# A change to a kernel

A Trainium2 kernel in raw Bass. Each change is traced through the code before it is run; then its result is given, and at the end why.

## The inputs

From the reference program:

~~~python
D_MODEL = 1024
BATCH = 1
SEQ = 256
DEPTH = 1
CHUNK = 64
PLE_DIM = 256
HEAD_DIM = 64
SWA_HEADS = 8
SWA_KV_HEADS = 2
SWA_GROUP = SWA_HEADS // SWA_KV_HEADS
WINDOW = 128
SWA_BLOCK = WINDOW
FOX_HEADS = 8
FOX_BLOCK = 128
D_FF = 4 * D_MODEL
N_BRANCH = 2
RMS_EPS = 1e-6
SWA_Q = SWA_HEADS * HEAD_DIM
SWA_KV = SWA_KV_HEADS * HEAD_DIM
FOX_W = FOX_HEADS * HEAD_DIM
GATE_W = N_BRANCH * D_MODEL
SPLIT_POINTS = tuple(np.cumsum([SWA_Q, SWA_KV, SWA_KV, FOX_W, FOX_W, FOX_W, FOX_HEADS]).tolist())
D_IN = SPLIT_POINTS[-1] + GATE_W
N_HEADS_A = 8
HEAD_DIM_A = 64
ROT_DIM = HEAD_DIM_A // 4
ROPE_THETA = 500000.0
N_HEADS_IDX = 8
HEAD_DIM_IDX = 64
TOPK_MAX = 256
Q_BLOCK = 128
N_HEADS_R = 4
HEAD_DIM_RK = 128
HEAD_DIM_RV = 256
RET_CHUNK = 128
RET_THETA = 10000.0
D_FF_2 = 2816
NORM_EPS = 1e-6
NEG = -1e30
D_IN_2 = sum(SPLIT_SIZES)
_drawn_inputs = setup_inputs
def setup_inputs(seed=0):
    out = dict(first_inputs(seed))
    for name, value in second_inputs(seed + 1).items():
        if name != "x":
            out[name + "_2"] = value
    return out
def setup_inputs(seed=0):
    import zlib
    import numpy as np
    out = dict(_drawn_inputs(seed))
    spreads = {}
    factors = {'g_mix': 6.805,
     'swa_sinks': 8.0,
     'g_mlp': 3.138,
     'g_ple': 132.809,
     'g_final': 2.716,
     'b_ada_2': 4.975,
     'norm1_w_2': 8.0,
     'gn_w_2': 8.0,
     'norm2_w_2': 8.0,
     'final_norm_w_2': 24.104}
    for name, (base, spread) in spreads.items():
        noise = np.random.default_rng([zlib.crc32(name.encode()), seed]).standard_normal(out[name].shape)
        drawn = base * np.exp(spread * noise) if base else spread * noise
        out[name] = __import__('jax').numpy.asarray(drawn.astype(out[name].dtype))
    for name, factor in factors.items():
        out[name] = (out[name] * factor).astype(out[name].dtype)
    return out
~~~

## The kernel

This version passes the check below. Parts that the changes do not touch are left out, as marked.

~~~python
from contextlib import ExitStack
import numpy as np
import concourse.bass as bass
from concourse import mybir
P = 128
F32 = mybir.dt.float32
F32R = mybir.dt.float32r
BF16 = mybir.dt.bfloat16
ALU = mybir.AluOpType
ACT = mybir.ActivationFunctionType
AX = mybir.AxisListType
SEQ = 256
# ... lines 13 to 36 left out
V_GMIX, V_GMLP, V_GPLE, V_NORM1, V_NORM2, V_GN, V_BADA, V_C = 0, 8, 16, 24, 32, 40, 48, 96
V_ROWS = 104
# ... lines 39 to 41 left out
C_UPPER = C_CAUSAL + KEYS
# ... lines 43 to 48 left out
def constants():
# ... lines 50 to 52 left out
    for t, (k0, k1) in enumerate(TILE_KEYS):
# ... lines 54 to 62 left out
        ang = np.arange(SEQ, dtype=np.float32)[:, None] * inv[None, :]
        h = dim // 2
        for t in range(TILES):
            c[:, c0 + t * h:c0 + (t + 1) * h] = np.cos(ang[t * P:(t + 1) * P])
            c[:, s0 + t * h:s0 + (t + 1) * h] = np.sin(ang[t * P:(t + 1) * P])
    decay = np.zeros((P, R_HEADS, KEYS), np.float64)
    for h in range(R_HEADS):
        log_g = np.log(1.0 - 2.0 ** (-5.0 - h))
        i0 = np.arange(SEQ)[None, :] - q
        decay[:, h, :SEQ] = np.where(i0 >= 0, np.exp(log_g * np.maximum(i0, 0)), 0.0)
        i1 = np.arange(P)[None, :] - q
        decay[:, h, SEQ:] = np.where(i1 >= 0, np.exp(log_g * np.maximum(i1, 0)), 0.0)
    decay = (decay * R_DK ** -0.5).astype(np.float32).reshape(P, R_HEADS * KEYS)
# ... lines 76 to 81 stand in the diff
    "ada_rows_in": "the modulation's rows, 128 columns a partition", "stored": "parts of the output written",
    "hi_done": "ACT: units' upper halves", "lo_done": "DVE: units' lower halves, the raw slot is free",
    "units_used": "PE: units' products done, the split slot is free", "last_first_tile": "PE: first tile of rows of a stage's last unit",
    "vec_T": "PE: vectors as columns", "vec_done": "ACT: their copies", "ones": "DVE: ones", "zeros": "DVE: zeros under the one-row table",
    "lf_zero": "DVE: zeros under the forget logs", "tables": "DVE: float32r tables", "nsink": "DVE: minus the sinks",
    "neg_half": "Pool: exponent -1/2", "pads_zero": "Pool: zeros beside the heads' keys and values", "dve_chain": "DVE: results that its next instruction reads",
    "wt_done": "PE: banks transposed", "wt_hi": "ACT: their upper halves", "wt_lo": "DVE: their lower halves, the bank is free",
    "affine": "DVE: modulated contraction tiles", "affine_lo": "DVE: lower halves of modulated pairs",
    "squares": "ACT: sums of squares", "ms_done": "DVE: mean squares", "rstd_done": "Pool: rstd", "rstd_id": "DVE: diag(rstd), a tile of rows each",
    "half_done": "DVE: rstd / 2", "nr8_done": "DVE: -rstd / 8", "h_done": "DVE: quarters of the residual",
    "hg_done": "DVE: quarters of residual * g_final", "y_ready": "DVE: the blocks' outputs (2, then 4)",
    "evac": "ACT: chunks out of their banks", "roped": "DVE: chunks rotated", "natT_bank": "PE: banks of transposed q, k",
    "natT_copied": "DVE: chunks of transposed q, k copied",
    "f_logit": "DVE: logits", "f_act": "ACT: steps of ln(1 + exp(-|f|))", "log_f": "DVE: log of the gates",
    "cum_done": "PE: cumulative sums", "cum_hi": "ACT: their upper halves", "cum_lo": "DVE: their lower halves",
    "scores_done": "PE: minus scores", "rmin_done": "DVE: row minima", "exp_done": "ACT: exponentials", "probs_done": "DVE: probabilities",
    "pt_done": "PE: probabilities transposed", "pt_copied": "ACT: their copy", "pv_done": "PE: heads' outputs",
    "aT_hi": "ACT: pairs of heads, upper halves", "aT_lo": "DVE: pairs of heads, lower halves",
    "index_done": "PE: index heads' products", "index_relu": "ACT: their relu", "index_sum": "DVE: heads added", "selected": "DVE: mask of the selected keys",
    "kq_done": "PE: keys by queries", "decayed": "DVE: times the decay", "av_done": "PE: heads' outputs", "gvar": "DVE: variance + eps",
    "grstd": "Pool: rstd of the group norm", "gshift": "DVE: -mean * rstd", "og_done": "ACT: normed heads", "y_gated": "DVE: gated heads' tiles",
    "gr_done": "DVE: silu gates' tiles", "gn_half": "DVE: group norm's weight / 2",
    "gated": "DVE: branches times their gates", "mixed_done": "DVE: merged halves' tiles",
    "hid_minor": "ACT: copies of the minor products of hidden units", "hid_sums": "DVE: hidden units out of their banks", "relu": "ACT: relu tiles", "squared": "ACT: squared tiles", "first_bank": "PE: first of the two banks of a chunk of hidden units", "hid_hi": "ACT: upper halves",
    "hid_lo": "DVE: lower halves", "pT_done": "PE: p transposed", "pT_hi": "ACT: upper half", "pT_lo": "DVE: lower half",
    "pp0_done": "ACT: bank 0 of p's projection copied", "pg_exp": "ACT: tanh of the embedding's gate",
    "c_tanh": "ACT: tanh(c / 2)", "silu_now": "DVE: this tile's silu(c)", "ada_used": "DVE: pieces of w_ada summed",
    "gate_bias_added": "Pool: gates' bias", "ada_hi": "ACT: sums' upper halves", "ada_lo": "DVE: sums' lower halves",
    "ada_rows": "PE: a norm's shift and scale summed over the partitions", "ada_rows_out": "ACT: their copy", "ada_cols": "PE: as columns",
    "mod_1": "DVE: columns of the first norm", "mod_2": "DVE: columns of the second norm", "gate_sum": "PE: gates' rows", "gate_b": "ACT: their copies",
    "ffn_minor": "ACT: copies of the minor products of a chunk's gate and up part", "ffn_sums": "DVE: a chunk's gate (odd counts) and up part (even) out of their banks", "ffn_tanh": "ACT: tanh(gate / 2)", "ffn_silu": "DVE: twice silu", "ffn_hid": "DVE: twice the hidden units",     "ffn_hi": "ACT: upper halves", "ffn_lo": "DVE: lower halves", "ffn_out": "PE: the output's banks",
# ... lines 113 to 130 left out
def build(nc, x, p, g_mix, w_in, b_forget, swa_sinks, w_br_swa, w_br_fox, w_mix_out, g_mlp, w_ff1, w_ff2,
# ... lines 132 to 143 left out
        for kp in range(4):
# ... lines 145 to 147 left out
        for half in range(2):
# ... lines 149 to 151 left out
    for half, kp in SQUARE:
        st.add([(0, 512, pair(w_mix_out[0], kp, 512 * half, 512))])
    U_FF = len(st.slot)
    for kp in range(4):
# ... lines 156 to 159 left out
        for kp in range(4):
            st.add([(0, 512, pair(ff1, kp, 512 * j, 512))])
        for kk in range(4):
            st.add([(0, 512, wide(ff2, 4 * (j - 1) + kk))])
    U_FFE = len(st.slot)
    for kk in range(4):
        st.add([(0, 512, wide(ff2, 4 * (FF_CHUNKS - 1) + kk))])
    U_PP = len(st.slot)
    for kk in range(2):
        st.add([(0, 512, wide(w_ple_proj[0], kk))])
    U_PG = len(st.slot)
    for half in range(2):
        for kp in range(4):
# ... lines 173 to 176 left out
        for kp in range(4):
            st.add([(0, n, pair(w_in_2, kp, c, n))])
    U_BR2 = len(st.slot)
    for half in range(2):
        for kp in range(2):
            st.add([(0, 512, pair(w_attn_proj_2, kp, 512 * half, 512))])
    U_RP = len(st.slot)
    for half in range(2):
        for kp in range(4):
            st.add([(0, 512, pair(w_ret_proj_2, kp, 512 * half, 512))])
    U_WO = len(st.slot)
    for half, kp in SQUARE:
# ... lines 189 to 208 left out
    with ExitStack() as ctx:
# ... lines 210 to 212 left out
        def sem(name):
            return sems[name]
# ... lines 215 to 218 left out
        xT_hi, xT_lo = xT[:, :, 0, :], xT[:, :, 1, :]
# ... lines 220 to 230 left out
        ones_r = sb("ones_r", [P, P], F32R)
        vrows = sb("vrows", [P, P])
        vec = sb("vec", [P, V_ROWS])
# ... lines 234 to 250 left out
        upper = cst[:, C_UPPER:C_UPPER + P]
# ... lines 252 to 336 left out
        GATE_BANKS = (4, 5, 7, 6)
        B = ctx.enter_context(nc.psum_tensor("B", [P, 8, 512], F32))
        landed = [ctx.enter_context(nc.semaphore(f"landed{i}")) for i in range(RAW)]
        hi_done, lo_done, units_used = sem("hi_done"), sem("lo_done"), sem("units_used")
# ... lines 341 to 344 left out
        def _(sp):
            def load(u):
                prev = st.previous(u)
                if prev is not None:
                    sp.wait_ge(lo_done, prev + 1)
# ... lines 350 to 355 left out
            for kk, name in enumerate((sem("first_in"), landed[0])):
# ... lines 357 to 369 left out
            with sp.Fori(1, FF_CHUNKS) as j:
                for r in range(8):
                    sp.wait_ge(lo_done, j * 8 + (U_FFL + r - RAW - 7))
# ... lines 373 to 379 left out
            with sp.Fori(0, (FN_CHUNKS - 1) // 2) as i:
                for q in range(12):
                    u = U_FNL + q
                    j0, e = 1 + q // 6, q % 6
                    sp.wait_ge(lo_done, i * 12 + (u - FFN_RAW + 1))
# ... lines 385 to 458 left out
        def _(act):
            done = [0]
            def split_hi(u, n, landed_at, used_at):
# ... lines 462 to 464 left out
                nc.scalar.activation(w_hi[:, u % SPLIT, :, 0:n], raw[:, st.slot[u], :, 0:n], ACT.Copy).then_inc(hi_done, 1)
            def split_to(u_last):
                for u in range(done[0], u_last + 1):
                    split_hi(u, spans(u), st.landed[u], u - SPLIT + 1 if u >= SPLIT else None)
                done[0] = max(done[0], u_last + 1)
            wt = [0]
            def wide_hi(banks, dst, kt0, scale=None, bias=None):
                for i, b in enumerate(banks):
                    act.wait_ge(sem("wt_done"), wt[0] + 1)
                    for kk in range(2):
                        kt = kt0 + 2 * i + kk
                        src = B[:, b, kk * SEQ:(kk + 1) * SEQ]
                        if scale is None:
                            if kk == 0:
                                last = nc.scalar.activation(dst[:, kt:kt + 2, :], B[:, b, :].rearrange("p (k n) -> p k n", k=2), ACT.Copy)
                        elif bias is None:
                            last = nc.scalar.activation(dst[:, kt, :], src, ACT.Copy, scale=vec[:, scale + kt:scale + kt + 1])
                        else:
                            last = nc.scalar.activation(dst[:, kt, :], src, ACT.Identity, scale=scale[:, kt:kt + 1], bias=bias[:, kt:kt + 1])
                    last.then_inc(sem("wt_hi"), 1)
                    wt[0] += 1
            squared_so_far = [0]
            def squares(k, half, ready, count, src=None, tiles=range(TILES)):
                src = h if src is None else src
                for t in tiles:
# ... lines 490 to 493 left out
                    nc.scalar.activation(junk[:, :], src[:, t, 512 * half:512 * half + 512], ACT.Square, scale=D ** -0.5,
                                         accum_out=sq[:, k, half, t:t + 1]).then_inc(sem("squares"), 1)
                    squared_so_far[0] += 1
            def head_exp(n, swa):
                act.wait_ge(sem("rmin_done"), n + 1)
                for t, (k0, k1) in enumerate(TILE_KEYS):
                    last = nc.scalar.activation(prob[:, n % 2, k0:k1], prob[:, n % 2, k0:k1], ACT.Exp, scale=-1.0,
# ... lines 501 to 503 left out
                last.then_inc(sem("exp_done"), 1)
            def head_pt(n):
                act.wait_ge(sem("pt_done"), n + 1)
                if n >= 2:
                    act.wait_ge(sem("pv_done"), n - 1)
                nc.scalar.activation(probT[:, n % 2, :], B[:, 6, 0:KEYS], ACT.Copy).then_inc(sem("pt_copied"), 1)
            def head_out_hi(m, kt):
                act.wait_ge(sem("pv_done"), 2 * m + 2)
                nc.scalar.activation(sT_hi[:, kt, :], B[:, 7, (m % 2) * SEQ:(m % 2 + 1) * SEQ], ACT.Copy).then_inc(sem("aT_hi"), 1)
            def to_nat(k, t, src, scale, dst=None):
                return nc.scalar.activation(nat[:, k % 2, t, 0:512] if dst is None else dst, src, ACT.Copy, scale=scale)
            act.dma_start(cst[:, C_IDENT:C_IDENT + P], consts[:, C_IDENT:C_IDENT + P]).then_inc(sem("ident_in"), 16)
            act.dma_start(vrows[0:8, :], g_mix[0].rearrange("(k p) -> k p", p=P)).then_inc(sem("g_mix_in"), 16)
# ... lines 517 to 532 stand in the diff
            split_to(5)
            squares(0, 1, None, 0)
            split_to(AHEAD + 3)
            act.wait_ge(sem("nr8_done"), 1)
            for c in range(5):
                split_to(4 * c + 3 + AHEAD)
                act.wait_ge(units_used, 4 * c + 4)
                if 2 <= c < 4:
                    act.wait_ge(sem("natT_bank"), c)
                if c == 1:
                    act.wait_ge(sem("pads_zero"), 4)
                for t in range(TILES):
                    bank = B[:, 2 * (c % 2) + t, :]
                    r = rstd[:, 0, t:t + 1]
                    if c == 1:
                        for dup in range(2):
                            to_nat(1, t, bank[:, 0:P].rearrange("p (g d) -> p g d", g=2), r,
                                   nat[:, 1, t, 0:2 * P].rearrange("p (g u d) -> p g u d", g=2, u=2)[:, :, dup, :])
                        to_nat(1, t, bank[:, P:2 * P].rearrange("p (h d) -> p h d", d=HD), r, values(va_pad)[:, t, :, :])
                        last = to_nat(1, t, bank[:, 2 * P:4 * P].rearrange("p (h d) -> p h d", d=HD), r, values(vb_pad)[:, t, 0:4, :])
                    elif c == 4:
                        to_nat(0, t, bank[:, 2 * P:2 * P + 8], r, fz[:, t, :])
                        last = to_nat(0, t, bank[:, 0:2 * P].rearrange("p (h d) -> p h d", d=HD), r, values(vb_pad)[:, t, 4:8, :])
                    else:
                        last = to_nat(c, t, bank, r if c == 3 else nr8[:, t:t + 1])
                last.then_inc(sem("evac"), 1)
                if c == 1:
                    act.wait_ge(sem("vec_T"), 2)
                    nc.scalar.activation(vec[:, 8:], B[:, 7, 8:V_ROWS], ACT.Copy).then_inc(sem("vec_done"), 1)
            for n in range(2 * HEADS + 4):
                u = 20 + n
                split_to(u + AHEAD)
                if n < 16 and n % 4 == 3:
                    c = 5 + n // 4
                    act.wait_ge(units_used, u + 1)
                    for t in range(TILES):
                        g = n // 4
                        last = nc.scalar.activation(gates[:, t, g // 2, 512 * (g % 2):512 * (g % 2) + 512], B[:, 2 * (c % 2) + t, :],
                                                    ACT.Tanh, scale=half_rstd[:, 0, t:t + 1])
                    last.then_inc(sem("evac"), 1)
                if n == 0:
# ... lines 574 to 576 left out
                    nc.scalar.activation(fa, fa, ACT.Exp, scale=-1.0).then_inc(sem("f_act"), 1)
                    act.wait_ge(sem("f_act"), 2)
                    nc.scalar.activation(fa, fa, ACT.Ln, bias=1.0).then_inc(sem("f_act"), 1)
                if n == 1:
                    act.wait_ge(sem("cum_done"), 1)
                    nc.scalar.activation(cum[:, :], B[0:LO_ROW + HEADS, 7, 0:KEYS], ACT.Copy).then_inc(sem("cum_hi"), 1)
# ... lines 583 to 589 left out
            wide_hi((2, 3), xT_hi, 0)
            split_to(U_MO + 1 + AHEAD)
            wide_hi((0, 1), xT_hi, 4)
            split_to(U_MO + 6 + AHEAD)
            wide_hi((4, 5), sT_hi, 0, V_GMLP)
            split_to(U_MO + 7 + AHEAD)
            nc.scalar.activation(ctmp, vec[:, V_C:V_C + 8], ACT.Tanh, scale=0.5).then_inc(sem("c_tanh"), 1)
            split_to(U_FF + AHEAD)
            wide_hi((6, 7), sT_hi, 4, V_GMLP)
# ... lines 599 to 617 left out
            def hidden_hi(b, count):
                act.wait_ge(sem("squared"), count)
                nc.scalar.activation(xT_hi[:, 2 * b:2 * b + 2, :], nat[:, 1, b, :].rearrange("p (k n) -> p k n", k=2),
                                     ACT.Copy).then_inc(sem("hid_hi"), 1)
# ... lines 622 to 631 left out
            with act.Fori(1, FF_CHUNKS) as j:
                def loop_split(r):
# ... lines 634 to 636 left out
                    nc.scalar.activation(w_hi[:, u % SPLIT, :, :], raw[:, st.slot[u], :, :], ACT.Copy).then_inc(hi_done, 1)
# ... lines 638 to 652 left out
            nc.scalar.activation(xT_hi[:, 4:6, :], B[:, 0, :].rearrange("p (k n) -> p k n", k=2), ACT.Copy).then_inc(sem("pT_hi"), 1)
            split_to(U_FFE + 3 + AHEAD)
            def ada_upper(i):
                for v, n, hi, _ in ADA_PARTS[i]:
                    nc.scalar.activation(hi[:, 0:n], ada_acc[:, v:v + n], ACT.Copy).then_inc(sem("ada_hi"), 1)
# ... lines 658 to 664 left out
            nc.scalar.activation(pp0, B[:, 0, :], ACT.Copy).then_inc(sem("pp0_done"), 1)
            act.wait_ge(sem("ada_used"), 4 * KT)
            def ple_gate(half, t):
                nc.scalar.activation(pg[:, t, 512 * half:512 * half + 512], B[:, 4 + 2 * half + t, :], ACT.Tanh,
                                     scale=half_rstd[:, 1, t:t + 1]).then_inc(sem("pg_exp"), 1)
# ... lines 670 to 688 left out
            nc.scalar.activation(ada_rows, B[0:8, 0, :], ACT.Copy).then_inc(sem("ada_rows_out"), 1)
# ... lines 690 to 699 left out
            def modulate(bank, kt0, a, b, buf, pairs=(0, 1)):
                if 0 in pairs:
                    act.wait_ge(sem("wt_done"), wt[0] + 1)
# ... lines 703 to 707 left out
                for pair in pairs:
                    for kk in (2 * pair, 2 * pair + 1):
                        k = kt0 + kk
                        m = nc.scalar.activation(v[:, kk * P:(kk + 1) * P], B[:, bank, kk * P:(kk + 1) * P], ACT.Identity,
                                                 scale=a[:, k:k + 1], bias=b[:, k:k + 1])
# ... lines 713 to 721 left out
            for q in range(60):
# ... lines 723 to 725 left out
                if 1 <= q < 5:
                    i = q - 1
                    act.wait_ge(sem("gate_sum"), i + 1)
                    nc.scalar.activation(gate_b[:, i // 2, 512 * (i % 2):512 * (i % 2) + 512], B[:, GATE_BANKS[i], :], ACT.Copy,
                                         scale=0.5).then_inc(sem("gate_b"), 1)
                if q % 4 == 3:
# ... lines 732 to 734 left out
                    for t in range(TILES):
                        bank = B[:, 2 * (c % 2) + t, :]
# ... lines 737 to 769 left out
                if q >= 47 and (q - 47) % 3 == 0 and (q - 47) // 3 < R_HEADS:
# ... lines 771 to 774 left out
                    for t in range(TILES):
                        last = nc.scalar.activation(nat[:, i % 2, t, 0:R_DV], B[:, 6 + i % 2, t * R_DV:(t + 1) * R_DV], ACT.Identity,
                                                    scale=grstd[:, i, t:t + 1], bias=gshift[:, i, t:t + 1])
# ... lines 778 to 798 left out
            def ffn_hi(par, count):
                act.wait_ge(sem("ffn_hid"), count)
                nc.scalar.activation(sT_hi[:, 2 * par:2 * par + 2, :], ffn_hid[:, par, :].rearrange("p (k n) -> p k n", k=2),
                                     ACT.Copy).then_inc(sem("ffn_hi"), 1)
# ... lines 803 to 809 left out
            def ffn_tanh(par, sums):
                act.wait_ge(sem("ffn_sums"), sums)
                nc.scalar.activation(ffn_act[:, par, :], ffn_gate[:, par, :], ACT.Tanh, scale=0.5).then_inc(sem("ffn_tanh"), 1)
# ... lines 813 to 816 left out
            with act.Fori(0, (FN_CHUNKS - 1) // 2) as i:
                def ffn_split(q):
# ... lines 819 to 822 left out
                    nc.scalar.activation(w_hi[:, u % SPLIT, :, :], raw[:, st.slot[u], :, :], ACT.Copy).then_inc(hi_done, 1)
# ... lines 824 to 837 left out
        def _(dve):
# ... lines 839 to 844 left out
            def split_to(u_last):
                for u in range(done[0], u_last + 1):
                    dve.wait_ge(hi_done, u + 1)
                    n = spans(u)
                    nc.vector.tensor_tensor(w_lo[:, u % SPLIT, :, 0:n], raw[:, st.slot[u], :, 0:n],
                                            w_hi[:, u % SPLIT, :, 0:n].bitcast(F32), ALU.subtract).then_inc(lo_done, 1)
                done[0] = max(done[0], u_last + 1)
            wt = [0]
            def wide_lo(banks, hi, lo, kt0, scale=None):
                for i, b in enumerate(banks):
                    dve.wait_ge(sem("wt_hi"), wt[0] + 1)
                    k = kt0 + 2 * i
                    if scale is None:
                        last = nc.vector.tensor_tensor(lo[:, k:k + 2, :], B[:, b, :].rearrange("p (k n) -> p k n", k=2),
                                                       hi[:, k:k + 2, :].bitcast(F32), ALU.subtract)
                    else:
                        for kt in (k, k + 1):
                            last = nc.vector.scalar_tensor_tensor(lo[:, kt, :], B[:, b, (kt - k) * SEQ:(kt - k + 1) * SEQ],
                                                                  vec[:, scale + kt:scale + kt + 1], hi[:, kt, :].bitcast(F32),
                                                                  ALU.mult, ALU.subtract)
                    last.then_inc(sem("wt_lo"), 1)
                    wt[0] += 1
# ... lines 867 to 873 left out
            def copy_T(k, dst, banks, n):
                for i, b in enumerate(banks):
# ... lines 876 to 880 left out
            def copy_T_scaled(k, dst, banks, factors):
                for i, b in enumerate(banks):
                    dve.wait_ge(sem("natT_bank"), natb[0] + 1)
                    for kk in range(2):
                        m = 2 * i + kk
                        last = nc.vector.tensor_scalar(dst[:, m, :], B[:, b, kk * SEQ:(kk + 1) * SEQ], factors[:, m:m + 1], None, ALU.mult)
                    natb[0] += 1
                last.then_inc(sem("natT_copied"), 1)
            def copy_T_halves(k, dst, banks, n, zeros):
                dve.wait_ge(sem("pads_zero"), zeros)
                for i, b in enumerate(banks):
                    dve.wait_ge(sem("natT_bank"), natb[0] + 1)
                    for e, rows in enumerate((slice(0, HD), slice(HD, P))):
# ... lines 894 to 896 left out
            def head_min(n, table, slope=1.0, floor=BIG):
# ... lines 898 to 900 left out
                for t, (k0, k1) in enumerate(TILE_KEYS):
# ... lines 902 to 904 left out
            def head_norm(n, swa):
                dve.wait_ge(sem("exp_done"), n + 1)
                if swa:
                    link(nc.vector.tensor_tensor(psum_e[:, n, :], psum_e[:, n, :], esink[:, n, :], ALU.add))
                link(nc.vector.reciprocal(rden[:, n, :], psum_e[:, n, :]))
                for t, (k0, k1) in enumerate(TILE_KEYS):
                    last = nc.vector.tensor_scalar(prob[:, n % 2, k0:k1], prob[:, n % 2, k0:k1], rden[:, n, t:t + 1], None, ALU.mult)
                last.then_inc(sem("probs_done"), 1)
            def head_out_lo(m, kt):
                dve.wait_ge(sem("aT_hi"), m + 1)
                nc.vector.tensor_tensor(sT_lo[:, kt, :], B[:, 7, (m % 2) * SEQ:(m % 2 + 1) * SEQ],
                                        sT_hi[:, kt, :].bitcast(F32), ALU.subtract).then_inc(sem("aT_lo"), 1)
            nc.vector.memset(one_row[:, :].bitcast(F32), 0.0).then_inc(sem("zeros"), 1)
            dve.wait_ge(sem("zeros"), 1)
            nc.vector.memset(one_row[:, 7:8].bitcast(F32), 1.0)
# ... lines 920 to 935 stand in the diff
            dve.wait_ge(sem("rstd_done"), 1)
            nc.vector.tensor_scalar(half_rstd[:, 0, :], rstd[:, 0, :], 0.5, None, ALU.mult).then_inc(sem("half_done"), 1)
            nc.vector.tensor_scalar(nr8, rstd[:, 0, :], -HD ** -0.5, None, ALU.mult).then_inc(sem("nr8_done"), 1)
            split_to(AHEAD + 3)
            dve.wait_ge(sem("ident_in"), 16)
            def pick_tables(heads):
                for i in heads:
                    nc.vector.tensor_copy(pick[0:LO_ROW, i, :], cst[0:LO_ROW, C_IDENT + i:C_IDENT + i + 1].to_broadcast([LO_ROW, P]))
                    low = C_IDENT + LO_ROW + i
                    last = nc.vector.tensor_copy(pick[LO_ROW:LO_ROW + HEADS, i, :], cst[LO_ROW:LO_ROW + HEADS, low:low + 1].to_broadcast([HEADS, P]))
                last.then_inc(sem("tables"), 1)
            dve.wait_ge(sem("sinks_in"), 16)
            nc.vector.tensor_scalar(nsink, sink, -1.0, None, ALU.mult).then_inc(sem("nsink"), 1)
# ... lines 949 to 967 left out
            for n in range(2 * HEADS + 4):
                if n == 0:
                    dve.wait_ge(sem("f_act"), 3)
                    dve.wait_ge(sem("lf_zero"), 1)
                    for row in (0, LO_ROW):
                        nc.vector.scalar_tensor_tensor(lf[:, :, row:row + HEADS], fz, 0.0, fa, ALU.min, ALU.subtract).then_inc(sem("log_f"), 1)
                if n == 2:
                    dve.wait_ge(sem("cum_hi"), 1)
                    low = slice(LO_ROW, LO_ROW + HEADS)
                    nc.vector.tensor_tensor(cum[low, :], B[low, 7, 0:KEYS], cum[low, :].bitcast(F32), ALU.subtract).then_inc(sem("cum_lo"), 1)
# ... lines 978 to 986 left out
            def gate_branch(g, half, bank):
                for t in range(TILES):
                    v = gates[:, t, g, 512 * half:512 * half + 512]
                    nc.vector.scalar_tensor_tensor(v, v, 1.0, B[:, bank + t, :], ALU.add, ALU.mult).then_inc(sem("gated"), 1)
# ... lines 991 to 995 left out
            def add_h(t, half, bank, factor=1.0):
                v = h[:, t, 512 * half:512 * half + 512]
                nc.vector.scalar_tensor_tensor(v, B[:, bank, :], factor, v, ALU.mult, ALU.add).then_inc(sem("h_done"), 1)
# ... lines 999 to 1031 left out
            def first_piece(q):
                dve.wait_ge(sem(f"ada_in{q}"), 16)
                nc.vector.tensor_scalar(ada_acc[:, 1536 * q:1536 * (q + 1)], ada_raw[:, q, :], silu_c[:, 0:1], None,
                                        ALU.mult).then_inc(sem("ada_used"), 1)
# ... lines 1036 to 1042 left out
            def hidden_lo(i, count):
                    dve.wait_ge(sem("hid_hi"), count)
                    nc.vector.tensor_tensor(xT_lo[:, 2 * i:2 * i + 2, :], nat[:, 1, i, :].rearrange("p (k n) -> p k n", k=2),
                                            xT_hi[:, 2 * i:2 * i + 2, :].bitcast(F32), ALU.subtract).then_inc(sem("hid_lo"), 1)
# ... lines 1047 to 1053 left out
            with dve.Fori(1, FF_CHUNKS) as j:
# ... lines 1055 to 1057 left out
                for r in range(AHEAD, 8 + AHEAD):
                    u = U_FFL + r
                    dve.wait_ge(hi_done, j * 8 + (u - 7))
                    nc.vector.tensor_tensor(w_lo[:, u % SPLIT, :, :], raw[:, st.slot[u], :, :],
                                            w_hi[:, u % SPLIT, :, :].bitcast(F32), ALU.subtract).then_inc(lo_done, 1)
                    if r >= 7 + AHEAD - 1:
                        hidden_lo(r - 9, j * 2 + (r - 8))
                    if r % 2 == 0:
# ... lines 1066 to 1068 left out
                        nc.vector.scalar_tensor_tensor(ada_acc[:, 1536 * q:1536 * (q + 1)], ada_raw[:, q, :], silu_now,
                                                       ada_acc[:, 1536 * q:1536 * (q + 1)], ALU.mult, ALU.add).then_inc(sem("ada_used"), 1)
# ... lines 1071 to 1075 left out
            nc.vector.tensor_tensor(xT_lo[:, 4:6, :], B[:, 0, :].rearrange("p (k n) -> p k n", k=2), xT_hi[:, 4:6, :].bitcast(F32),
                                    ALU.subtract).then_inc(sem("pT_lo"), 1)
# ... lines 1078 to 1089 left out
            def ada_lower(i):
                for v, n, hi, lo in ADA_PARTS[i]:
                    ada_parts[0] += 1
                    dve.wait_ge(sem("ada_hi"), ada_parts[0])
                    nc.vector.tensor_tensor(lo[:, 0:n], ada_acc[:, v:v + n], hi[:, 0:n].bitcast(F32),
                                            ALU.subtract).then_inc(sem("ada_lo"), 1)
            def add_ple(half, tiles):
                for t in tiles:
# ... lines 1098 to 1101 left out
                    nc.vector.scalar_tensor_tensor(hv, v, 0.5, hv, ALU.mult, ALU.add).then_inc(sem("h_done"), 1)
                    dve.wait_ge(sem("h_done"), 9 + 2 * half + t)
                    nc.vector.tensor_tensor(v, hv, g_row[:, 512 * half:512 * half + 512], ALU.mult).then_inc(sem("hg_done"), 1)
# ... lines 1105 to 1111 left out
            nc.vector.tensor_scalar(half_rstd[:, 1, :], rstd[:, 2, :], 0.5, None, ALU.mult).then_inc(sem("half_done"), 1)
# ... lines 1113 to 1120 left out
            def ple_mean_squares(t):
# ... lines 1122 to 1125 left out
                nc.vector.scalar_tensor_tensor(ms[:, 4, one], ms[:, 3, one], EPS, ms[:, 4, one], ALU.mult, ALU.add).then_inc(sem("ms_done"), 1)
            def scaled_identity(k, roots, tiles=range(TILES)):
                dve.wait_ge(sem("rstd_done"), roots)
                for t in tiles:
                    nc.vector.tensor_scalar(rstd_id[:, t, :], ident, rstd[:, k, t:t + 1], None, ALU.mult).then_inc(sem("rstd_id"), 1)
            modulated = [0]
            def split_modulated(t, kt0, buf, pairs=(0, 1)):
# ... lines 1133 to 1137 left out
                for pair in pairs:
# ... lines 1139 to 1141 left out
                    nc.vector.tensor_tensor(xT_lo[:, k:k + 2, rows], v[:, 2 * pair:2 * pair + 2, :], xT_hi[:, k:k + 2, rows].bitcast(F32),
                                            ALU.subtract).then_inc(sem("affine_lo"), 1)
# ... lines 1144 to 1152 left out
            nc.vector.tensor_scalar(vec[:, V_GN:V_GN + 8], vec[:, V_GN:V_GN + 8], 0.5, None, ALU.mult).then_inc(sem("gn_half"), 1)
# ... lines 1154 to 1165 left out
            for t in range(TILES):
                nc.vector.tensor_scalar(h[:, t, :], pg[:, t, :], rstd[:, 3, t:t + 1], None, ALU.mult).then_inc(sem("y_ready"), 1)
# ... lines 1168 to 1189 left out
            for q in range(60):
# ... lines 1191 to 1239 left out
                if q in (40, 44):
                    dve.wait_ge(sem("evac"), 9 + c)
                    for t in range(TILES):
                        v = gr[:, t, 512 * (c - 10):512 * (c - 9)]
                        nc.vector.scalar_tensor_tensor(v, v, 1.0, B[:, 2 * ((c - 1) % 2) + t, :], ALU.add, ALU.mult).then_inc(sem("gr_done"), 1)
                if q >= 44 and (q - 44) % 3 == 0 and (q - 44) // 3 < R_HEADS:
# ... lines 1246 to 1250 left out
                    nc.vector.tensor_tensor(prob[:, i % 2, :], B[:, 4 + i % 2, 0:KEYS], decay[:, i, :], ALU.mult).then_inc(sem("decayed"), 1)
# ... lines 1252 to 1266 left out
                if q >= 48 and (q - 48) % 3 == 0 and (q - 48) // 3 < R_HEADS:
                    i = (q - 48) // 3
                    dve.wait_ge(sem("og_done"), i + 1)
                    for t in range(TILES):
                        v = gr[:, t, i * R_DV:(i + 1) * R_DV]
                        nc.vector.tensor_tensor(v, nat[:, i % 2, t, 0:R_DV], v, ALU.mult).then_inc(sem("y_gated"), 1)
            wide_lo((4, 5), xT_hi, xT_lo, 0, V_GN)
            wide_lo((6, 7), xT_hi, xT_lo, 4, V_GN)
            def gate_branch2(g, half, bank):
                for t in range(TILES):
                    v = gates2[g, half][:, t, :]
                    nc.vector.scalar_tensor_tensor(v, v, 1.0, B[:, bank + t, :], ALU.add, ALU.mult).then_inc(sem("gated"), 1)
# ... lines 1279 to 1332 left out
            def ffn_lo(par, count):
                dve.wait_ge(sem("ffn_hi"), count)
                nc.vector.tensor_tensor(sT_lo[:, 2 * par:2 * par + 2, :], ffn_hid[:, par, :].rearrange("p (k n) -> p k n", k=2),
                                        sT_hi[:, 2 * par:2 * par + 2, :].bitcast(F32), ALU.subtract).then_inc(sem("ffn_lo"), 1)
            def ffn_hidden(par, count, minor):
# ... lines 1338 to 1343 left out
                nc.vector.scalar_tensor_tensor(a, a, 1.0, ffn_gate[:, par, :], ALU.add, ALU.mult).then_inc(sem("ffn_silu"), 1)
                dve.wait_ge(sem("ffn_silu"), count)
                nc.vector.tensor_tensor(ffn_hid[:, par, :], ffn_hid[:, par, :], a, ALU.mult).then_inc(sem("ffn_hid"), 1)
# ... lines 1347 to 1349 left out
            with dve.Fori(0, (FN_CHUNKS - 1) // 2) as i:
                def ffn_split(q):
                    u = U_FNL + q
                    dve.wait_ge(hi_done, i * 12 + (u + 1))
                    nc.vector.tensor_tensor(w_lo[:, u % SPLIT, :, :], raw[:, st.slot[u], :, :],
                                            w_hi[:, u % SPLIT, :, :].bitcast(F32), ALU.subtract).then_inc(lo_done, 1)
# ... lines 1356 to 1364 left out
            def final_norm(t, halves=(0, 1)):
                dve.wait_ge(sem("rstd_done"), 8 + t)
                for half in halves:
                    hv = h[:, t, 512 * half:512 * half + 512]
                    nc.vector.scalar_tensor_tensor(hv, hv, rstd[:, 6, t:t + 1], grow2[:, 512 * half:512 * half + 512], ALU.mult,
                                                   ALU.mult).then_inc(sem("y_ready"), 1)
# ... lines 1371 to 1382 left out
        def _(pe):
# ... lines 1384 to 1396 left out
            def unit_T(u, xh, xl, kt0, banks, first, last):
                s = u % SPLIT
                for i in range(4):
                    bank, c0 = banks[i // 2], SEQ * (i % 2)
# ... lines 1401 to 1409 left out
            def unit_T2(u, x2, kt0, first, last, sums=None, free=None):
                s = u % SPLIT
                for i in range(4):
# ... lines 1413 to 1415 left out
                    for kk in range(2):
                        nc.tensor.matmul(B[:, i, :], w_hi[:, s, kk, cols], x2[:, kt0 + kk, :, :].rearrange("p e n -> p (e n)"),
                                         start=first and kk == 0, stop=False)
# ... lines 1419 to 1423 left out
            def unit_rows(u, xh, xl, kt0, t, bank, first, last):
                s, n = u % SPLIT, spans(u)
                rows = slice(t * P, (t + 1) * P)
                for kk in range(2):
                    m = mm3(B[:, bank, 0:n], xh[:, kt0 + kk, rows], xl[:, kt0 + kk, rows], w_hi[:, s, kk, 0:n], w_lo[:, s, kk, 0:n],
                            first and kk == 0, last and kk == 1)
                return m
            def unit_T2_first(u, x2, kt0, first):
                s = u % SPLIT
                for i in range(4):
                    cols = slice(i * P, (i + 1) * P)
                    for kk in range(2):
                        nc.tensor.matmul(B[:, i, :].rearrange("p (e n) -> p e n", e=2)[:, :, 0:P], w_hi[:, s, kk, cols],
                                         x2[:, kt0 + kk, :, 0:P], start=first and kk == 0, stop=False)
# ... lines 1438 to 1457 left out
            def unit_wide(u, xh, xl, kt, banks, first, last):
                s = u % SPLIT
                for t in range(TILES):
                    rows = slice(t * P, (t + 1) * P)
                    for half in range(2):
                        m = mm3(B[:, banks[t][half], :], xh[:, kt, rows], xl[:, kt, rows], w_hi[:, s, half, :], w_lo[:, s, half, :],
                                first, last)
                m.then_inc(units_used, 1)
            def transposes(banks, src, name, nk=2):
                for i, b in enumerate(banks):
                    for kk in range(nk):
                        for t in range(TILES):
                            m = nc.tensor.transpose(B[:, b, kk * SEQ + t * P:kk * SEQ + (t + 1) * P], src(t, 2 * i + kk), ident)
                    m.then_inc(sem(name), 1)
            def head_pt(n):
# ... lines 1473 to 1475 left out
                for i, (k0, q0) in enumerate(((0, 0), (P, P), (2 * P, 2 * P))):
                    m = nc.tensor.transpose(B[:, 6, i * P:(i + 1) * P], prob[:, n % 2, k0:k0 + P], ident)
                m.then_inc(sem("pt_done"), 1)
            def head_pv(n, pad, hv):
                pe.wait_ge(sem("pt_copied"), n + 1)
                m_, odd = n // 2, n % 2
                if not odd and m_ >= 1:
                    pe.wait_ge(sem("aT_lo"), m_)
                c0 = 2 * HD * hv + (0 if odd else HD)
                f0 = (m_ % 2) * SEQ
                nc.tensor.matmul(B[:, 7, f0:f0 + SEQ], pad[:, 0, c0:c0 + P], probT[:, odd, 0:SEQ], start=not odd, stop=False)
                nc.tensor.matmul(B[:, 7, f0 + P:f0 + SEQ], pad[:, 1, c0:c0 + P], probT[:, odd, SEQ:KEYS],
# ... lines 1488 to 1507 stand in the diff
                    if u:
# ... lines 1509 to 1526 stand in the diff
                    nc.tensor.transpose(B[:, 7, 0:V_ROWS], vrows[0:V_ROWS, :], ident[0:V_ROWS, 0:V_ROWS]).then_inc(sem("vec_T"), 1)
                if c >= 1:
                    k = c - 1
                    pe.wait_ge(sem("evac"), c)
                    if k:
                        pe.wait_ge(sem("natT_copied"), k)
                    if k == 1:
                        transposes((4,), lambda t, kk: nat[:, 1, t, kk * P:(kk + 1) * P], "natT_bank")
                    else:
                        transposes((4, 5), lambda t, kk: nat[:, k % 2, t, kk * P:(kk + 1) * P], "natT_bank")
            for n in range(2 * HEADS + 4):
                u = 20 + n
                c = u // 4
                kp = u % 4
                if n < 16:
                    if kp == 0:
                        pe.wait_ge(sem("evac"), c - 1)
                    pe.wait_ge(lo_done, u + 1)
                    unit_pair(u, xT_hi, xT_lo, 2 * kp, (2 * (c % 2), 2 * (c % 2) + 1), kp == 0, kp == 3)
                else:
# ... lines 1547 to 1552 left out
                    pe.wait_ge(lo_done, u + 1)
                    unit_pair(u, sT_hi, sT_lo, 2 * (i % 2), ((2, 3), (0, 1))[i // 2], i % 2 == 0, i % 2 == 1)
                if n < 16:
# ... lines 1556 to 1567 left out
                    for t, (k0, k1) in enumerate(TILE_KEYS):
                        m = nc.tensor.matmul(B[:, 4 + n % 2, k0:k1], qT[:, pair_, t * P:(t + 1) * P], keys[:, 0:k1 - k0], start=swa, stop=swa or t == 1)
                    m.then_inc(sem("scores_done"), 1)
                if n == 1:
# ... lines 1572 to 1574 left out
                    for c0 in (0, P):
                        nc.tensor.matmul(B[0:LO_ROW + HEADS, 7, c0:c0 + P], lf[:, 0, :], upper, start=True, stop=True)
                    nc.tensor.matmul(B[0:LO_ROW + HEADS, 7, SEQ:KEYS], lf[:, 0, :], ones, start=True, stop=False)
                    nc.tensor.matmul(B[0:LO_ROW + HEADS, 7, SEQ:KEYS], lf[:, 1, :], upper, start=False, stop=True).then_inc(sem("cum_done"), 1)
# ... lines 1579 to 1589 left out
            for i in range(4):
                u = U_BR + 4 + i
                pe.wait_ge(lo_done, u + 1)
# ... lines 1593 to 1598 left out
            for i, (half, kp) in enumerate(SQUARE):
                if half == 0:
                    pe.wait_ge(sem("wt_lo"), 4 + kp + 1)
                elif kp == 0:
                    pe.wait_ge(sem("mixed_done"), 4)
                pe.wait_ge(lo_done, U_MO + i + 1)
# ... lines 1605 to 1614 left out
            for kp in range(4):
                u = U_FF + kp
                pe.wait_ge(sem("wt_lo"), 8 + kp + 1)
                pe.wait_ge(lo_done, u + 1)
# ... lines 1619 to 1623 left out
            def hidden_chunk(j, opens):
                for r in range(4):
                    pe.wait_ge(lo_done, j * 8 + (U_FFL + r - 7))
                    unit_T2(U_FFL + r, sT, 2 * r, r == 0, r == 3, "relu", j * 2 - 1 if r == 0 else None)
                for r in range(4):
                    if r % 2 == 0:
                        pe.wait_ge(sem("hid_lo"), j * 2 - (1 if r == 0 else 0))
                    pe.wait_ge(lo_done, j * 8 + (U_FFL + r - 3))
# ... lines 1632 to 1637 left out
            for r in range(4):
                if r % 2 == 0:
                    pe.wait_ge(sem("hid_lo"), 2 * FF_CHUNKS - 1 + r // 2)
                pe.wait_ge(lo_done, U_FFE + r + 1)
                unit_wide(U_FFE + r, xT_hi, xT_lo, r, acc, False, r == 3)
            pe.wait_ge(sem("pT_lo"), 1)
            for r in range(2):
                pe.wait_ge(lo_done, U_PP + r + 1)
# ... lines 1646 to 1658 left out
            for kp in range(4):
                pe.wait_ge(sem("wt_lo"), 12 + (kp + 1 if kp else 2))
                pe.wait_ge(lo_done, U_PG + kp + 1)
# ... lines 1662 to 1664 left out
            for kp in range(4):
                pe.wait_ge(lo_done, U_PG + 4 + kp + 1)
# ... lines 1667 to 1675 left out
            def gate_rows_sum(i):
                _, _, hi, lo = ADA_PARTS[2][i // 2]
                cols, bank = slice(512 * (i % 2), 512 * (i % 2) + 512), GATE_BANKS[i]
# ... lines 1679 to 1681 left out
            def normed_rows(src, t, banks):
                for i, b in enumerate(banks):
# ... lines 1684 to 1687 left out
                    m.then_inc(sem("wt_done"), 1)
# ... lines 1689 to 1694 left out
            for kp in range(4):
# ... lines 1696 to 1700 left out
                pe.wait_ge(lo_done, U_IN2 + kp + 1)
                unit_rows(U_IN2 + kp, xT_hi, xT_lo, 2 * kp, 0, 0, kp == 0, kp == 3)
            for kp in range(4):
                pe.wait_ge(sem("affine_lo"), 4 + kp + 1)
                unit_rows(U_IN2 + kp, xT_hi, xT_lo, 2 * kp, 1, 1, kp == 0, kp == 3).then_inc(units_used, 1)
# ... lines 1706 to 1708 left out
            for q in range(4, 60):
# ... lines 1710 to 1715 left out
                pe.wait_ge(lo_done, u + 1)
# ... lines 1717 to 1777 left out
            for i in range(4):
# ... lines 1779 to 1781 left out
                pe.wait_ge(lo_done, u + 1)
                unit_pair(u, sT_hi, sT_lo, 2 * (i % 2), ((2, 3), (0, 1))[i // 2], i % 2 == 0, i % 2 == 1)
            for i in range(8):
                u = U_RP + i
                kp = i % 4
                pe.wait_ge(sem("wt_lo"), 20 if i == 4 else 16 + max(kp + 1, 2))
                pe.wait_ge(lo_done, u + 1)
# ... lines 1789 to 1792 left out
            for i, (half, kp) in enumerate(SQUARE[0:4]):
                if half == 0:
                    pe.wait_ge(sem("wt_lo"), 20 + kp + 1)
                pe.wait_ge(lo_done, U_WO + i + 1)
# ... lines 1797 to 1800 left out
            for t in range(TILES):
                for i, (half, kp) in enumerate(SQUARE[4:8], 4):
# ... lines 1803 to 1807 left out
                    if t == 0:
                        if half == 0:
                            pe.wait_ge(sem("wt_lo"), 20 + kp + 1)
                        pe.wait_ge(lo_done, u + 1)
# ... lines 1812 to 1824 left out
            for kp in range(4):
                pe.wait_ge(sem("affine_lo"), 12 + kp + 1)
                pe.wait_ge(lo_done, U_FN + kp + 1)
                unit_T2_second(U_FN + kp, xT, 2 * kp, kp == 3)
            def two_chunks(i, opens):
                for half in range(2):
                    for e in range(6):
# ... lines 1832 to 1834 left out
                        pe.wait_ge(lo_done, i * 12 + (u + 1))
# ... lines 1836 to 1843 left out
            pe.wait_ge(lo_done, U_FNE + 2)
# ... lines 1845 to 1871 left out
~~~

## The check

Each version is built for the chip and then run in the instruction-level simulator with its race detector on. The run must end, and the outputs must be finite and agree with the reference within bounds. A version can fail by a data race, a semaphore race, a deadlock, NaN or inf, wrong values, a read of memory that it has not written, or a refusal by the build. The simulator fills memory that was never written with NaN and refuses most reads of bytes that still belong to an earlier tile.

## Change 1, to the kernel above

~~~diff
--- before.py
+++ after.py
@@ -76,6 +76,7 @@
     return c, decay
 SIGNALS = {
     "ident_in": "identity", "first_in": "first contraction tile of the first unit", "first_hi": "ACT: its upper half", "first_lo": "DVE: its lower half", "consts_in": "the other constants", "x_q0": "x, first quarter of the columns", "x_q1": "x, second quarter", "x_in1": "x, second half",
+    "x_T": "PE: x's first contraction tile transposed", "x_hi": "ACT: upper half of x's first contraction tile", "x_lo": "DVE: its lower half",
     "g_mix_in": "g_mix's rows", "vectors_in": "the other vectors' rows", "sinks_in": "sinks", "forget_in": "forget gates' bias",
     "g_row_in": "g_final", "grow2_in": "final_norm_w_2", "p_in": "p", "decay_in": "decay tables", "gate_bias_in": "gates' part of b_ada",
     "ada_in0": "w_ada piece 0", "ada_in1": "w_ada piece 1", "ada_in2": "w_ada piece 2", "ada_in3": "w_ada piece 3",
@@ -517,16 +518,20 @@
             act.wait_ge(sem("vec_T"), 1)
             nc.scalar.activation(vec[:, 0:8], B[:, 7, 0:8], ACT.Copy).then_inc(sem("vec_done"), 1)
             act.wait_ge(sem("vec_done"), 1)
-            wide_hi((2,), xT_hi, 0, V_GMIX)
             act.wait_ge(sem("first_in"), 16)
             nc.scalar.activation(w_hi[:, 0, 0, :], raw[:, 0, 0, :], ACT.Copy).then_inc(sem("first_hi"), 1)
+            for kk, (bank, x_half) in enumerate(((2, sem("x_hi")), (6, sem("wt_hi")))):
+                act.wait_ge((sem("x_T"), sem("wt_done"))[kk], 1)
+                nc.scalar.activation(xT_hi[:, kk, :], B[:, bank, 0:SEQ], ACT.Copy,
+                                     scale=vec[:, V_GMIX + kk:V_GMIX + kk + 1]).then_inc(x_half, 1)
+            wt[0] = 1
             act.wait_ge(landed[0], 16)
             nc.scalar.activation(w_hi[:, 0, 1, :], raw[:, 0, 1, :], ACT.Copy).then_inc(hi_done, 1)
             done[0] = 1
             wide_hi((3,), xT_hi, 2, V_GMIX)
             split_to(1)
             wide_hi((4,), xT_hi, 4, V_GMIX)
-            split_to(2)
+            split_to(3)
             wide_hi((5,), xT_hi, 6, V_GMIX)
             split_to(4)
             squares(0, 0, None, 0)
@@ -920,16 +925,21 @@
             nc.vector.memset(lf, 0.0).then_inc(sem("lf_zero"), 1)
             nc.vector.memset(ones, 1.0).then_inc(sem("ones"), 1)
             dve.wait_ge(sem("vec_done"), 1)
-            wide_lo((2,), xT_hi, xT_lo, 0, V_GMIX)
             for kk, (upper_half, lower_half) in enumerate(((sem("first_hi"), sem("first_lo")), (hi_done, lo_done))):
                 dve.wait_ge(upper_half, 1)
                 nc.vector.tensor_tensor(w_lo[:, 0, kk, :], raw[:, 0, kk, :], w_hi[:, 0, kk, :].bitcast(F32),
                                         ALU.subtract).then_inc(lower_half, 1)
+                if kk == 0:
+                    for k, (x_upper, x_lower) in enumerate(((sem("x_hi"), sem("x_lo")), (sem("wt_hi"), sem("wt_lo")))):
+                        dve.wait_ge(x_upper, 1)
+                        nc.vector.scalar_tensor_tensor(xT_lo[:, k, :], B[:, (2, 6)[k], 0:SEQ], vec[:, V_GMIX + k:V_GMIX + k + 1],
+                                                       xT_hi[:, k, :].bitcast(F32), ALU.mult, ALU.subtract).then_inc(x_lower, 1)
+                    wt[0] = 1
             done[0] = 1
             wide_lo((3,), xT_hi, xT_lo, 2, V_GMIX)
             split_to(1)
             wide_lo((4,), xT_hi, xT_lo, 4, V_GMIX)
-            split_to(2)
+            split_to(3)
             wide_lo((5,), xT_hi, xT_lo, 6, V_GMIX)
             split_to(5)
             mean_square(0, 4).then_inc(sem("ms_done"), 1)
@@ -1488,20 +1498,24 @@
                                  start=False, stop=bool(odd)).then_inc(sem("pv_done"), 1)
             def ones_products(n):
                 for _ in range(n):
-                    nc.tensor.matmul(B[:, 6, 0:P], ones_r[:, :], ones_r[:, :], start=True, stop=True)
+                    nc.tensor.matmul(B[:, 1, :], ones_r[:, :], ones_r[:, None, :].to_broadcast([P, 4, P]), start=True, stop=True)
             pe.wait_ge(sem("ones"), 1)
-            ones_products(12)
+            ones_products(6)
             pe.wait_ge(sem("ident_in"), 16)
             pe.wait_ge(sem("g_mix_in"), 16)
             nc.tensor.transpose(B[:, 7, 0:8], vrows[0:8, :], ident[0:8, 0:8]).then_inc(sem("vec_T"), 1)
             pe.wait_ge(sem("x_q0"), 32)
-            transposes((2,), lambda t, k: h[:, t, k * P:(k + 1) * P], "wt_done")
-            ones_products(9)
+            for bank, k, name in ((2, 0, "x_T"), (6, 1, "wt_done")):
+                transposes((bank,), lambda t, kk: h[:, t, k * P:(k + 1) * P], name, 1)
+            ones_products(2)
+            pe.wait_ge(sem("x_q1"), 32)
+            transposes((3,), lambda t, k: h[:, t, (2 + k) * P:(3 + k) * P], "wt_done")
+            ones_products(1)
             for c in range(5):
                 banks = (2 * (c % 2), 2 * (c % 2) + 1)
                 for kp in range(4):
                     u = 4 * c + kp
-                    if c == 0:
+                    if c == 0 and kp:
                         pe.wait_ge(sem("wt_lo"), kp + 1)
                     if c >= 2 and kp == 0:
                         pe.wait_ge(sem("evac"), c - 1)
@@ -1509,18 +1523,17 @@
                         pe.wait_ge(lo_done, u + 1)
                         unit_pair(u, xT_hi, xT_lo, 2 * kp, banks, kp == 0, kp == 3)
                     else:
-                        for kk, lower_half in enumerate((sem("first_lo"), lo_done)):
-                            if kk:
-                                pe.wait_ge(sem("x_q1"), 32)
-                                transposes((3,), lambda t, k: h[:, t, (2 + k) * P:(3 + k) * P], "wt_done")
+                        for kk, (x_half, lower_half) in enumerate(((sem("x_lo"), sem("first_lo")), (sem("wt_lo"), lo_done))):
+                            pe.wait_ge(x_half, 1)
                             pe.wait_ge(lower_half, 1)
                             for t in range(TILES):
                                 rows = slice(t * P, (t + 1) * P)
                                 m = mm3(B[:, banks[t], :], xT_hi[:, kk, rows], xT_lo[:, kk, rows], w_hi[:, 0, kk, :], w_lo[:, 0, kk, :],
                                         kk == 0, False)
                         m.then_inc(units_used, 1)
+                    if u < 2:
                         pe.wait_ge(sem("x_in1"), 32)
-                        transposes((4, 5), lambda t, k: h[:, t, (4 + k) * P:(5 + k) * P], "wt_done")
+                        transposes((4 + u,), lambda t, k: h[:, t, (4 + 2 * u + k) * P:(5 + 2 * u + k) * P], "wt_done")
                 if c == 1:
                     pe.wait_ge(sem("vectors_in"), 112)
                     pe.wait_ge(sem("vec_done"), 1)
~~~

### Trace

1. The hunks in order.
   - SIGNALS gains `x_T`, `x_hi` and `x_lo`.
   - ACT: the two-tile `wide_hi((2,))` becomes two single-tile copies, bank 2 to `xT_hi[:, 0, :]` and bank 6 to `xT_hi[:, 1, :]`, after `first_hi`. `wt[0] = 1` is set by hand, and `split_to(2)` becomes `split_to(3)`.
   - DVE: `wide_lo((2,))` becomes two single-tile subtractions between `first_lo` and `lo_done`. `split_to(2)` becomes `split_to(3)`.
   - PE: `ones_products` writes all of bank 1 from a broadcast operand. x's tiles 0 and 1 go to banks 2 and 6. The transposes of bank 3 move ahead of unit 0, bank 4 follows unit 0, bank 5 follows unit 1. The `wt_lo` wait for unit 0 moves inside its kk loop.

2. Semaphores. The three names are reached through `sem(name)`, which reads `sems[name]`. Lines 210 to 212, where `sems` is made, are left out. All the other sems the diff names, `landed` aside, are keys of SIGNALS. The list holds well under 200 names beside `landed`; of the 256 hardware semaphores on the core some are reserved.

3. PE counts of `wt_done`. `transposes(..., name, 1)` has nk=1: kk=0, t=0 and 1, writing columns 0:128 and 128:256. Bank 2 gives `x_T` = 1, bank 6 gives `wt_done` = 1, bank 3 gives 2. At u=0, `4 + u` is bank 4 with x tiles 4 and 5, giving 3. At u=1 it is bank 5 with tiles 4+2+k = 6 and 7, giving 4. `if u < 2` holds only for c=0, kp=0 and 1. The lambdas are called inside the same trip, so late binding of `k` or `u` does no harm. The total of 4 equals the old total, so later counts such as `8 + kp + 1` stand.

4. Does PE read x before it lands? Tiles 0 and 1 are columns 0:256, the first quarter, after `x_q0` at 32. Tiles 2 and 3 follow `x_q1`; tiles 4 to 7 follow `x_in1`. Each wait stands directly ahead of its transposes.

5. ACT. It waits `first_in`, raises `first_hi`, waits `x_T` at 1, copies bank 2 columns 0:256 with `vec[:, V_GMIX + 0]` and raises `x_hi`. It then waits `wt_done` at 1, copies bank 6 with column 1 and raises `wt_hi` to 1. `act.wait_ge(sem("vec_done"), 1)` covers the read of `vec`. With `wt[0] = 1`, `wide_hi((3,))` waits `wt_done` at 2, bank 4 waits 3, bank 5 waits 4. These match step 3 bank by bank.

6. DVE. It waits `first_hi`, writes `w_lo[:, 0, 0, :]`, raises `first_lo`, waits `x_hi`, reads bank 2, raises `x_lo`, waits `wt_hi` at 1, reads bank 6 and raises `wt_lo` to 1. It then waits `hi_done` and raises `lo_done`. ACT's order is `first_hi`, `x_hi`, `wt_hi`, `hi_done`, so no wait crosses another. With `wt[0] = 1`, `wide_lo((3,))` waits `wt_hi` at 2. The operation, in0 * vec - hi, is the one `wide_lo` applies with a scale.

7. PE unit 0. For kk=0 it waits `x_lo` and `first_lo`; for kk=1 `wt_lo` at 1 and `lo_done` at 1. Does that cover `xT_hi` from ACT? DVE raised `x_lo` only after waiting for `x_hi`, and `wt_lo` only after `wt_hi`. `w_hi` is covered likewise through `first_lo` and `lo_done`. Units 1 to 3 wait `wt_lo` at 2, 3 and 4, for banks 3, 4 and 5.

8. Could the moved `x_q1` wait hang? It now precedes unit 0, while `lo_done` = 1 needs only `vec_T`, `x_T`, `wt_done` at 1 and the loads. PE has issued all of those transposes before that wait, so even a load held on `lo_done` 1 would not close a cycle. The lines that issue the x loads are left out.

9. Could bank 5 after unit 1 hang? Unit 1 needs `wt_lo` 2 and `lo_done` 2. ACT gives bank 3's half and unit 1's half before it waits for bank 4's `wt_done` 3, which follows unit 0 only. DVE serves bank 3 and `split_to(1)` before bank 4. After that PE raises `wt_done` 4 without needing anything from bank 4. No cycle.

10. Does `split_to(3)` before bank 5 close one? Unit 3's `split_hi` waits for its load and, if SPLIT were as small as 2, for `units_used` at 2. Unit 1 completes without bank 5 (step 9). Its load can wait at most for `lo_done` of an earlier unit, and DVE splits units 2 and 3 in the same order after bank 4. Both engines use the same position, and `split_to(4)` and `split_to(5)` continue from `done[0]` = 4.

11. PSUM banks. The page "PSUM — Partial Sum Buffer" of the Trainium skill says two engines on one bank and quadrant at once collide, reads included.
    - Bank 2: PE writes, ACT reads after `x_T`, DVE reads after `x_hi`. ACT's next read is bank 6.
    - Bank 6: PE writes, ACT reads after `wt_done` 1, DVE after `wt_hi` 1. While DVE reads bank 6, ACT moves to SBUF work and then bank 3.
    - Bank 1: `ones_products` now writes it. No other engine has read it yet, and unit 0's t=1 products open with start at kk=0. The moved warm-up no longer touches bank 6; had it stayed there, `ones_products(2)` would have destroyed tile 1.
    - Banks 3, 4, 5: each is written before its own `wt_done` and read afterwards.

12. Reuse. c=1 writes banks 2 and 3 after PE waited for `x_lo` and for `wt_lo` at 4. Bank 6 returns with head transposes, far behind `wt_lo` 1. Banks 4 and 5 return after `wt_lo` 4 and `evac`. The `vec_T` transpose at c=1 is in bank 7 behind `vec_done`, untouched.

13. `has_written`: later transposes into the same bank clear bits but not data, per the PSUM page, so `x_T`'s first 128 columns survive the second transpose. Unit 0's first matmul into bank 1 carries start, so the ones are not accumulated.

14. The new operand: `ones_r[:, None, :].to_broadcast([P, 4, P])` is 128 partitions by 4 x 128 = 512 moving columns, within the 128x512 limit, and 512 fp32 fill exactly one bank. Steps of 0 are plain element steps in a read; partitions stay in dim 0. `ones_r` is read as before, after `ones` at 1. The output is 2-D, [P, 512], against a 3-D input: counts agree at 512. Whether the builder wants equal ranks is not printed; elsewhere, in `unit_T2`, the operand is rearranged to 2-D. This stays a small risk.

15. Weighing. Counts, banks and cross-engine order all close. The riskiest new access is DVE's and ACT's read of bank 6, closed by `wt_done` 1, then `wt_hi` 1, with the ones moved to bank 1. The remaining doubt is the builder's view of the broadcast operand. The forecast is a pass.

Verdict before the run: it passes the check (chance of passing: 87 in 100).

### Result

The version passed the check. It also gave the right result on a Trainium2 chip.

## Why change 1 passed

A near version failed with a data race:

~~~text
PsumBankConflict: PSUM bank conflict (core 0): DVE READ(B) and the earlier Activation READ(B) both use PSUM bank 2, partitions 0-31, and nothing orders them: the earlier instruction is Activation instruction #6 and engine DVE is only synchronized with Activation instructions through #5.
Prior Instruction I-706 : ACT Activation out=[dt.float32r@xT_set+512:[[4096, 128], [1, 256]]] in=[dt.float32@B_set+1280:[[4096, 128], [1, 256]], 0, dt.float32@vec_set+1:[[104, 128], [1, 1]], 0] func=ActivationFunctionType.Copy  update:S[wt_hi]++1
[cut]
~~~

From that version to this one (the hunks that bear on the fault; one other is left out):

~~~diff
--- before.py
+++ after.py
@@ -521,7 +521,7 @@
             act.wait_ge(sem("first_in"), 16)
             nc.scalar.activation(w_hi[:, 0, 0, :], raw[:, 0, 0, :], ACT.Copy).then_inc(sem("first_hi"), 1)
-            act.wait_ge(sem("wt_done"), 1)
-            for kk, x_half in enumerate((sem("x_hi"), sem("wt_hi"))):
-                nc.scalar.activation(xT_hi[:, kk, :], B[:, 2, kk * SEQ:(kk + 1) * SEQ], ACT.Copy,
+            for kk, (bank, x_half) in enumerate(((2, sem("x_hi")), (6, sem("wt_hi")))):
+                act.wait_ge((sem("x_T"), sem("wt_done"))[kk], 1)
+                nc.scalar.activation(xT_hi[:, kk, :], B[:, bank, 0:SEQ], ACT.Copy,
                                      scale=vec[:, V_GMIX + kk:V_GMIX + kk + 1]).then_inc(x_half, 1)
             wt[0] = 1
@@ -933,5 +933,5 @@
                     for k, (x_upper, x_lower) in enumerate(((sem("x_hi"), sem("x_lo")), (sem("wt_hi"), sem("wt_lo")))):
                         dve.wait_ge(x_upper, 1)
-                        nc.vector.scalar_tensor_tensor(xT_lo[:, k, :], B[:, 2, k * SEQ:(k + 1) * SEQ], vec[:, V_GMIX + k:V_GMIX + k + 1],
+                        nc.vector.scalar_tensor_tensor(xT_lo[:, k, :], B[:, (2, 6)[k], 0:SEQ], vec[:, V_GMIX + k:V_GMIX + k + 1],
                                                        xT_hi[:, k, :].bitcast(F32), ALU.mult, ALU.subtract).then_inc(x_lower, 1)
                     wt[0] = 1
@@ -1499,5 +1499,5 @@
             def ones_products(n):
                 for _ in range(n):
-                    nc.tensor.matmul(B[:, 6, :], ones_r[:, :], ones_r[:, None, :].to_broadcast([P, 4, P]), start=True, stop=True)
+                    nc.tensor.matmul(B[:, 1, :], ones_r[:, :], ones_r[:, None, :].to_broadcast([P, 4, P]), start=True, stop=True)
             pe.wait_ge(sem("ones"), 1)
             ones_products(6)
@@ -1506,5 +1506,6 @@
             nc.tensor.transpose(B[:, 7, 0:8], vrows[0:8, :], ident[0:8, 0:8]).then_inc(sem("vec_T"), 1)
             pe.wait_ge(sem("x_q0"), 32)
-            transposes((2,), lambda t, k: h[:, t, k * P:(k + 1) * P], "wt_done")
+            for bank, k, name in ((2, 0, "x_T"), (6, 1, "wt_done")):
+                transposes((bank,), lambda t, kk: h[:, t, k * P:(k + 1) * P], name, 1)
             ones_products(2)
             pe.wait_ge(sem("x_q1"), 32)
~~~

The place most likely to break is the new hand-over by single tiles. DVE starts its subtraction on tile 0 as soon as `x_hi` rises, while ACT goes straight on to copy tile 1.

In the near version both tiles lay in bank 2. ACT read `B[:, 2, kk * SEQ:(kk + 1) * SEQ]`, and its second copy starts at 2*512 + 256 = 1280, the `B_set+1280` of instruction #6. DVE's wait on `x_hi` covered ACT only through #5. The DVE line is cut; likely it is the k=0 `scalar_tensor_tensor`, since k=1 waits for `wt_hi`. Both accesses are reads, of different columns. The PSUM skill page counts reads against reads on one bank and quadrant as a collision, and the message enforces that.

Here PE puts tile 0 in bank 2 and tile 1 in bank 6 with `for bank, k, name in ((2, 0, "x_T"), (6, 1, "wt_done"))`. ACT and DVE follow with `(2, 6)`. DVE reads bank 2 while ACT may read bank 6, and DVE reads bank 6 only after `wt_hi`, when ACT has left it. The warm-up `ones_products` moved to bank 1, so its later calls do not overwrite tile 1. Bank 1 is opened afresh by unit 0's `kk == 0` start.

The trace in hindsight. The forecast was right. Step 11 decided it: it went through each bank with reads against reads in view, and noted "ACT's next read is bank 6", exactly what the near version lacked. Steps 3, 5 and 6 supply the counts: `wt_done` 1, 2, 3, 4 for banks 6, 3, 4, 5, with `wt[0] = 1` on both engines. Step 2's "well under 200 names" rests on printed lines; those that make `sems` are left out. The pass settles step 14's doubt about the 3-D broadcast operand against a 2-D output, and step 2's doubt about `sems`.

To carry over. When a hand-over between ACT and DVE is split into smaller pieces, check that the piece one engine still reads is not in the same PSUM bank and quadrant as the piece the other starts on, even if both only read.
